# A change to a kernel

A Trainium2 kernel in Tile. Each change is traced through the code before it is run; then its result is given, and at the end why.

## The inputs

From the reference program:

~~~python
D_MODEL = 1024
BATCH = 1
SEQ = 1024
DEPTH = 1
DSA_PATTERNS = ((128, 1), (512, 4), (2048, 16))
DSA_GROUPS = 3
DSA_HEADS = 8
DSA_HEAD_DIM = 64
DSA_WIDTH = DSA_HEADS * DSA_HEAD_DIM
DSA_BLOCK = 128
ROPE_THETA = 10000.0
GDN_HEADS = 8
GDN_KEY_DIM = 64
GDN_VAL_DIM = 64
GDN_K_WIDTH = GDN_HEADS * GDN_KEY_DIM
GDN_V_WIDTH = GDN_HEADS * GDN_VAL_DIM
GDN_CONV = 4
GDN_CHUNK = 64
NORM_EPS = 1e-6
IN_SIZES = (
    DSA_GROUPS * 3 * DSA_WIDTH,
    DSA_WIDTH,
    2 * GDN_K_WIDTH + GDN_V_WIDTH,
    GDN_V_WIDTH,
    GDN_HEADS,
    GDN_HEADS,
    D_MODEL,
    D_MODEL,
)
IN_WIDTH = sum(IN_SIZES)
kernel_name = 'hybrid_dilated_attn_gated_deltanet_block'
_drawn_inputs = setup_inputs
def setup_inputs(seed: int = 0) -> dict:
    key = jax.random.key(seed)
    ks = jax.random.split(key, 12)
    f32 = jnp.float32
    x = jax.random.normal(ks[0], (BATCH, SEQ, D_MODEL), f32)
    norm_w = 1.0 + 0.05 * jax.random.normal(ks[1], (DEPTH, D_MODEL), f32)
    w_in = jax.random.normal(ks[2], (DEPTH, D_MODEL, IN_WIDTH), f32) * D_MODEL ** -0.5
    conv_w = jax.random.normal(ks[3], (DEPTH, GDN_CONV, 2 * GDN_K_WIDTH + GDN_V_WIDTH), f32) * GDN_CONV ** -0.5
    a_log = jnp.log(jax.random.uniform(ks[4], (DEPTH, GDN_HEADS), f32, 1.0, 16.0))
    dt_bias = 0.5 * jax.random.normal(ks[5], (DEPTH, GDN_HEADS), f32)
    gdn_norm_w = 1.0 + 0.05 * jax.random.normal(ks[6], (DEPTH, GDN_VAL_DIM), f32)
    w_up_a = jax.random.normal(ks[7], (DEPTH, DSA_WIDTH, D_MODEL), f32) * DSA_WIDTH ** -0.5
    w_up_b = jax.random.normal(ks[8], (DEPTH, GDN_V_WIDTH, D_MODEL), f32) * GDN_V_WIDTH ** -0.5
    w_out = jax.random.normal(ks[9], (DEPTH, D_MODEL, D_MODEL), f32) * D_MODEL ** -0.5
    final_norm_w = 1.0 + 0.05 * jax.random.normal(ks[10], (D_MODEL,), f32)
    return {'x': x, 'norm_w': norm_w, 'w_in': w_in, 'conv_w': conv_w, 'a_log': a_log,
            'dt_bias': dt_bias, 'gdn_norm_w': gdn_norm_w, 'w_up_a': w_up_a, 'w_up_b': w_up_b,
            'w_out': w_out, 'final_norm_w': final_norm_w}
def setup_inputs(seed=0):
    import zlib
    import numpy as np
    out = dict(_drawn_inputs(seed))
    spreads = {}
    factors = {'gdn_norm_w': 3.654}
    for name, (base, spread) in spreads.items():
        noise = np.random.default_rng([zlib.crc32(name.encode()), seed]).standard_normal(out[name].shape)
        drawn = base * np.exp(spread * noise) if base else spread * noise
        out[name] = jnp.asarray(drawn.astype(out[name].dtype))
    for name, factor in factors.items():
        out[name] = (out[name] * factor).astype(out[name].dtype)
    return out
~~~

## The kernel

This version passes the check below. Parts that the changes do not touch are left out, as marked.

~~~python
from contextlib import ExitStack
from itertools import zip_longest
import numpy as np
import concourse.bass as bass
import concourse.tile as tile
from concourse import mybir
from concourse._compat import with_exitstack
F32 = mybir.dt.float32
F16 = mybir.dt.float16
BF16 = mybir.dt.bfloat16
AF = mybir.ActivationFunctionType
ALU = mybir.AluOpType
AX = mybir.AxisListType
PSUM = bass.MemoryType.PSUM
S = 1024
D = 1024
KT = 8
EPS = 1e-6
H_SCALE = 16.0
W_SCALE = 256.0
P_SCALE = 1.0 / (H_SCALE * W_SCALE)
NEG = -1.0e30
U_ATT = 0
U_GDN = 18
U_Z = 24
U_GATE = 28
def att_unit(g, hs, what):
    return U_ATT + (g * 2 + hs) * 3 + what
def gdn_unit(hb, what):
    return U_GDN + hb * 3 + what
RUNS = 32
RUNS7 = 28
SEVENS = ([att_unit(g, hs, w) for g in (1, 0) for hs in range(2) for w in range(2)]
          + [U_GATE + i for i in (0, 6, 7)] + [U_Z + i for i in range(4)])
SOLVE_LATER = 1500
SILU = ((1, 2), (0, 0), (1, 0))
ATT_LEAD = 4
ATT_PACE = (2, 2, 1)
ATT_PACE_LAST = (2, 1, 1)
V_LAG = 14
K_LAG = 4
Q_LAG = (10, 4)
PACE = (4, 3)
UW_LAG = (8, 10, 6)
OB_LAG = 12
ZS = 1
SCAN_LEAD = 6
OG = 2
TURN_LAG = 16
SUMS_AT = (4, 36, 68, 100)
MERGE_TICKS = 5
V_GAP = 8
GM_LAG = 2
PG_LAG = 20
WO_FIRST = 14
WO_LAG = 24
SIG_AHEAD = 2
PAIR_TICKS = 4
M_LAG = 12
@with_exitstack
def hybrid_block(ctx: ExitStack, tc: tile.TileContext, A):
    nc = tc.nc
    V, SC, PE, GP = nc.vector, nc.scalar, nc.tensor, nc.gpsimd
    def STT(out, in0, scalar, in1, op0, op1, eng=None):
        (eng or V).scalar_tensor_tensor(out, in0, scalar, in1, op0=op0, op1=op1)
    def TT(out, in0, in1, op, eng=None):
        (eng or V).tensor_tensor(out, in0, in1, op)
    ctx.enter_context(tc.manual_schedule(engines={nc.tensor.engine}))
    base = ctx.enter_context(tc.tile_pool(name="base", bufs=1))
    ps = ctx.enter_context(tc.tile_pool(name="ps", bufs=1, space=PSUM))
    def bank(tag, bufs):
        return ps.tile([128, 512], F32, name=f"ps_{tag}", tag=tag, bufs=bufs)
    start = [ctx.enter_context(ExitStack()) for _ in range(2)]
    wst = ctx.enter_context(tc.tile_pool(name="wst", bufs=1))
    sp = start[0].enter_context(tc.tile_pool(name="start", bufs=1))
    spr = start[1].enter_context(tc.tile_pool(name="startr", bufs=1, side="right"))
    xt = sp.tile([128, 4, D], F32, name="xt")
    xs = {i: spr.tile([128, KT, 256], F32, name=f"xs{i}") for i in (2, 3)}
    nwr = spr.tile([128, D], F32, name="nwr")
    def load_xt(t, c):
        cs = slice(512 * c, 512 * c + 512)
        nc.sync.dma_start(out=xt[:, t, cs], in_=A["x"][t * 128:t * 128 + 128, cs])
    def load_x(i):
        for c in range(2):
            nc.sync.dma_start(out=xs[i][:, 4 * c:4 * c + 4], in_=A["xT"][i - 2, :, 4 * c:4 * c + 4])
    for c in range(2):
        load_xt(0, c)
    nc.sync.dma_start(out=nwr, in_=A["nwr"])
    cons = base.tile([128, A["cons"].shape[1]], F32, name="cons")
    nc.sync.dma_start(out=cons[:, :128 + KT], in_=A["cons"][:, :128 + KT])
    off = [0]
    def part(n):
        off[0] += n
        return cons[:, off[0] - n:off[0]]
    ident = part(128)
    normw = part(KT)
    later = part(128)
    upto = part(128)
    ones = part(128)
    half_ind = part(2)
    upto64 = part(64)
    hide64 = part(64)
    convw = part(48).rearrange("p (c j) -> p c j", j=4)
    alog = part(8)
    dtb = part(8)
    gnw = part(1)
    hide_b = base.tile([128, 64], BF16, name="hide_b")
    ident_b = base.tile([128, 128], BF16, name="ident_b")
    cw = base.tile([128, 12, 4], F32, name="cw")
    epsc = base.tile([128, 1], F32, name="epsc")
    V.memset(epsc, EPS)
    onec = base.tile([128, 1], F32, name="onec")
    V.memset(onec, 1.0)
# ... lines 114 to 116 left out
    V.tensor_scalar(nw16, normw, H_SCALE, None, op0=ALU.mult)
    first = base.tile([128, 1], F32, name="first")
    SC.activation(first, epsc, AF.Sqrt)
# ... lines 120 to 125 left out
        st = wst.tile([128, 4, n], F32, name="wstage", tag="wstage", bufs=2)
# ... lines 127 to 130 left out
    def w_lo(st, hi, lo, c):
        STT(lo[:, 4 * c:4 * c + 4], st, W_SCALE, hi[:, 4 * c:4 * c + 4], ALU.mult, ALU.subtract)
    def w_tile(n):
        return wst.tile([128, KT, 256], F16, name=n, tag=n, bufs=2)
# ... lines 135 to 149 left out
    def proj(w, ct, hf, out):
        hi, lo = w
        p = bank("mm", 3)
# ... lines 153 to 232 left out
    class Seven:
# ... lines 234 to 242 left out
                    st = wst.tile([128, 4, 256], F32, name="wstage", tag="wstage", bufs=2)
# ... lines 244 to 247 left out
        def split(self, n):
# ... lines 249 to 253 left out
            for b, name in enumerate(self.PAIRS[n]):
                if name not in self.part:
# ... lines 256 to 258 left out
                    in_turn(V.tensor_tensor(self.part[name], self.part[x], self.part[y], ALU.add))
                in_turn(SC.activation(t[:, b, 0], self.part[name], AF.Copy, scale=W_SCALE))
                STT(t[:, b, 1], self.part[name], W_SCALE, t[:, b, 0], ALU.mult, ALU.subtract)
# ... lines 262 to 278 left out
    def seven_products(blocks, out, product=by_channel):
        x, q = bank("mm", 3), bank("mm", 3)
# ... lines 281 to 285 left out
        def copy(dst, src):
            with tc.high_priority():
                SC.copy(dst, src)
        y, rest = [], []
        def seed_y():
            y.append(bank("mm", 3))
            copy(y[0], x)
        def keep():
            rest.append(wst.tile([128, 512], F32, name="x7", tag="x7", bufs=1))
            copy(rest[0], q)
        yield from step(0, x, seed_y, True)
        yield from step(1, q, keep, True)
        yield from step(2, x, lambda: copy(q, x))
# ... lines 299 to 321 left out
    def rstd(i, acc):
        pr = bank("G", 2)
# ... lines 324 to 327 left out
        SC.activation(r, pr[:, 0:2], AF.Sqrt, bias=epsc, scale=1.0 / D)
        V.reciprocal(r, r)
        TT(diag, ident[:, None, :].to_broadcast([128, 2, 128]), r[:, :, None].to_broadcast([128, 2, 128]), ALU.mult)
    def spread(i):
        pb = bank("G", 2)
        PE.matmul(pb[:, :256], lhsT=ones, rhs=diag.rearrange("p a b -> p (a b)"), start=True, stop=True)
        return pb
    def scale_x(i, pb, c, eng=None):
        for k in range(4 * c, 4 * c + 4):
            x = xs[i][:, k]
            STT(x, x, nw16[:, k:k + 1], pb[:, :256], ALU.mult, ALU.mult, eng)
    def split_h(i, c, n=4):
        for k in range(4 * c, 4 * c + 4, n):
            x, hl = xs[i][:, k:k + n], [h[:, k:k + n, i * 256:i * 256 + 256] for h in (h_hi, h_lo)]
            SC.copy(hl[0], x)
# ... lines 343 to 347 left out
    def rstd_rows(t):
# ... lines 349 to 352 left out
        SC.activation(s0, s0, AF.Identity, bias=epsc, scale=1.0 / D)
        SC.activation(s1, s1, AF.Sqrt, bias=s0, scale=1.0 / D)
        V.reciprocal(s1, s1)
    def scale_rows(t):
        for c in range(2):
            x, n = xt[:, t, 512 * c:512 * c + 512], nwr[:, 512 * c:512 * c + 512]
            STT(x, x, ss[:, 2 * t + 1:2 * t + 2], n, ALU.mult, ALU.mult)
    def turn_rows(t):
        pts = [bank("G", 2), bank("G", 2)]
# ... lines 362 to 364 left out
    def split_rows(t, pts, cs=(0, 1)):
        for c in cs:
# ... lines 367 to 369 left out
            STT(lo, p, H_SCALE, hi, ALU.mult, ALU.subtract)
# ... lines 371 to 390 left out
    qk = [[bank("mm", 3), bank("mm", 3)], [bank("S", 2), bank("S", 2)]]
    ss = base.tile([128, 8], F32, name="ss0")
    with tc.manual_schedule(engines={nc.vector.engine, nc.scalar.engine}):
# ... lines 394 to 398 left out
        V.tensor_scalar(wq[0][:, 0:4], stage[0], W_SCALE, None, op0=ALU.mult)
# ... lines 400 to 451 left out
        V.tensor_copy(hide_b, hide64)
        V.tensor_copy(ident_b, ident)
        V.tensor_scalar(cw, convw, 0.5 * P_SCALE, None, op0=ALU.mult)
        q = [bank("mm", 3), bank("O", 1)]
# ... lines 456 to 476 left out
    def rope_evict(p, ct, offset=None, rest=None):
        with tc.high_priority(offset=offset):
            x = rp.tile([128, 512], F32, name="rx", tag="rx", bufs=3)
            if rest is None:
                SC.copy(x, p)
            else:
                STT(x, p, -1.0, rest, ALU.mult, ALU.subtract)
        return x
    def rope_half(g, pt, hf, ab, offset=0):
        d = DIL[g]
        ts = slice(hf * 512, hf * 512 + 512)
        with tc.high_priority(offset=offset):
            cos, sin = tabs[:, 0, ts], tabs[:, 1, ts]
            for n, (u, v, op) in (("A", (0, 1, ALU.subtract)), ("B", (1, 0, ALU.add))):
# ... lines 491 to 500 left out
                SC.copy(dst[0], ov)
# ... lines 502 to 532 left out
    def rope_first(g, ws, pieces):
# ... lines 534 to 539 left out
        ab = [q, [bank("S", 2), bank("S", 2)]]
# ... lines 541 to 564 left out
    def v_unit(g, tiles):
# ... lines 566 to 569 left out
        def gen(w):
            wh, wl = w
            Vh, Vl = start()
            for jj in range(4):
                p = bank("mm", 3)
                for u in range(2):
                    j = 2 * jj + u
                    for i, _ in enumerate(mm3_steps(
                            p[:, u * 256:u * 256 + 256], (lambda k: tok(g, h_hi, k, j), lambda k: tok(g, h_lo, k, j)),
                            (lambda k: wh[:, k], lambda k: wl[:, k]), first=(u == 0))):
                        if u == 1 and i == KT - 1:
                            with tc.high_priority():
# ... lines 582 to 584 left out
                                STT(vl, p, H_SCALE * P_SCALE, vh, ALU.mult, ALU.subtract)
                        if i % 2:
                            yield
        def gen7(w):
            vs = start()
            def out(c, hf, p, rest):
# ... lines 591 to 594 left out
                with tc.high_priority():
                    if rest is not None:
                        rest = rest.rearrange("p (i c) -> p i c", c=128)
                        x = rp.tile([128, 4, 128], F32, name="vx", tag="ro", bufs=2)
                        STT(x, p, -1.0, rest, ALU.mult, ALU.subtract)
                        p = x
                    SC.activation(vh, p, AF.Copy, scale=H_SCALE * P_SCALE)
                    STT(vl, p, H_SCALE * P_SCALE, vh, ALU.mult, ALU.subtract)
# ... lines 603 to 605 left out
    def att_run(g, hs, ts, pace):
# ... lines 607 to 619 left out
        def scores(s):
            j, par = steps[s]
            kb = blocks(j)
            nk = len(kb)
# ... lines 624 to 627 left out
            psc = bank("S", 2)
            ks = slice(kb[0] * 128, kb[0] * 128 + 128 * nk)
# ... lines 630 to 639 left out
            for u in range(2):
                hd = 2 * u + par
                with tc.high_priority():
                    V.tensor_tensor_reduce(P[:, u, :128 * nk], psc[:, u * 256:u * 256 + 128 * nk], mask,
                                           -cexp, -NEG, ALU.add, ALU.min, accum_out=osb[:, 256 + hd:257 + hd])
            for u in range(2):
                hd = 2 * u + par
                SC.activation(P[:, u, :128 * nk], P[:, u, :128 * nk], AF.Exp, bias=osb[:, 256 + hd:257 + hd],
                              scale=-1.0, accum_out=osb[:, 260 + hd:261 + hd])
        def turn(s):
            nk = len(blocks(steps[s][0]))
            P = Ps.pop(s)
            pt = bank("G", 2)
# ... lines 653 to 659 left out
            with tc.high_priority():
                SC.copy(th[:, :n], pt[:, :n])
                TT(tl[:, :n], pt[:, :n], th[:, :n], ALU.subtract)
            ths[s] = th, tl
        def values(s):
            j, par = steps[s]
            kb = blocks(j)
            nk = len(kb)
            th, tl = ths.pop(s)
            if par == 0:
                pos[j] = bank("O", 1)
            po = pos[j]
            for u in range(2):
# ... lines 673 to 675 left out
                for i, b in enumerate(kb):
# ... lines 677 to 686 left out
            SC.copy(osb[:, :256], po[:, :256])
# ... lines 688 to 705 left out
    def combine(hs, j, osb):
# ... lines 707 to 711 left out
        V.tensor_copy(md[:, 0], osb[:, 256:264])
        V.tensor_copy(md[:, 1:3], og[:, :, 256:264])
# ... lines 714 to 719 left out
        SC.activation(f, sml, AF.Exp, scale=-1.0)
# ... lines 721 to 723 left out
        V.reciprocal(mx[:, 2], mx[:, 1])
        STT(f, f, 1.0 / H_SCALE, mx[:, 2:3].to_broadcast([128, 3, 4]), ALU.mult, ALU.mult)
# ... lines 726 to 732 left out
        def turn_out():
            pt = bank("G", 2)
            for c in range(2):
                PE.transpose(pt[:, c * 128:c * 128 + 128], acc[:, c * 128:c * 128 + 128], ident)
            SC.copy(acc, pt[:, :256])
# ... lines 738 to 744 left out
    STT(wbas[:, :, 16:32], wba, W_SCALE, wbas[:, :, 0:16], ALU.mult, ALU.subtract)
# ... lines 746 to 763 left out
    def gate_spill(br, dt, hf, p, rest=None):
# ... lines 765 to 767 left out
        if rest is not None:
            STT(t, p, -1.0, rest, ALU.mult, ALU.subtract)
            p = t
        SC.activation(t, p, AF.Tanh, scale=0.5 * P_SCALE)
        eng = nc.scalar if (br, dt // 2) > ("b", 0) else nc.sync
        eng.dma_start(out=gsp[br, dt][:, hf * 512:hf * 512 + 512], in_=t)
    def quarter_of(k0, t0):
        return [lambda k, x=x: x[:, k0 + k, t0:t0 + 512] for x in (h_hi, h_lo)]
    mov7.update({n: quarter_of(*q) for n, q in ((0, (0, 0)), (3, (4, 0)), (6, (4, 512)))})
    mov7.update({n: [lambda k, x=x: x[:, k] for x in tl] for n, tl in sums.items()})
    def sums_of_h(k):
        x = {}
        for i in range(2):
            for j in range(2):
                x[i, j] = rp.tile([128, 512], F32, name="hx", tag=f"rt{j + 1}" if i == 0 else "ro", bufs=1 if i == 0 else 2)
                ts = slice(512 * j, 512 * j + 512)
                in_turn(V.tensor_tensor(x[i, j], h_hi[:, 4 * i + k, ts], h_lo[:, 4 * i + k, ts], ALU.add))
        TT(x[0, 0], x[0, 0], x[0, 1], ALU.subtract)
        TT(x[0, 1], x[1, 1], x[0, 1], ALU.subtract)
        STT(x[1, 1], x[1, 1], -1.0, x[0, 0], ALU.mult, ALU.subtract)
        STT(x[1, 0], x[1, 1], -1.0, x[1, 0], ALU.mult, ALU.subtract)
        for n, t in ((4, x[0, 0]), (1, x[0, 1]), (2, x[1, 1]), (5, x[1, 0])):
            hi, lo = [y[:, k] for y in sums[n]]
            SC.copy(hi, t)
            TT(lo, t, hi, ALU.subtract)
    sets = [(g, hs) for g in (2, 1, 0) for hs in range(2)]
    tiles = {}
# ... lines 795 to 828 left out
    def conv_unit(hb, what, dst_of, then=None):
        def gen(w):
            for c in range(2):
# ... lines 832 to 834 left out
                for hf in range(2):
                    def take(p):
                        with tc.high_priority():
                            xc = pp_.tile([128, 515], F32, name="xc", tag="xc", bufs=2)
                            if hf == 0:
                                V.memset(xc[:, 0:3], 0.0)
                            else:
                                V.tensor_copy(xc[:, 0:3], last[0][:, 512:515])
                            SC.copy(xc[:, 3:515], p)
                            a = pp_.tile([128, 512], F32, name="ca", tag="ca", bufs=2)
                            SC.activation(a, p, AF.Copy, scale=cw[:, cidx, 3:4])
                            for j in (2, 1, 0):
                                STT(a, xc[:, j:j + 512], cw[:, cidx, j:j + 1], a, ALU.mult, ALU.add)
# ... lines 848 to 855 left out
                            else:
                                th = pp_.tile([128, 512], F32, name="cth", tag="cth", bufs=1)
                                SC.activation(th, a, AF.Tanh)
                                for d, of in parts:
                                    STT(d, of(th), 1.0, of(a), ALU.add, ALU.mult)
# ... lines 861 to 865 left out
    def by_chunk(dst, x, hbs=(0, 1)):
        for hb in hbs:
            for b in range(2):
                r = slice(64 * b, 64 * b + 64)
                V.tensor_copy(dst[r, :, b ^ hb], x[r, :, 4 * hb:4 * hb + 4])
    for hb in range(2):
        conv_unit(hb, 1, lambda c, hb=hb: kT[2 * hb + c])
# ... lines 873 to 875 left out
    pba = bank("O", 1)
# ... lines 877 to 886 left out
    STT(ba, pv[:, :, 0:16], P_SCALE, ba, ALU.mult, ALU.add)
# ... lines 888 to 891 left out
    V.tensor_scalar(beta, beta, 1.0, None, op0=ALU.add)
    V.reciprocal(beta, beta)
    TT(gg, ba[:, :, 8:16], dtb[:, None, :].to_broadcast([128, 8, 8]), ALU.add)
    STT(tmpa, gg, -1.0, gg, ALU.mult, ALU.max)
    SC.activation(tmpa, tmpa, AF.Exp, scale=-1.0)
    SC.activation(tmpa, tmpa, AF.Ln, bias=onec)
    STT(gg, gg, 0.0, tmpa, ALU.max, ALU.add)
    ea = pp_.tile([128, 8], F32, name="ea")
    SC.activation(ea, alog, AF.Exp)
    STT(gg, gg, -1.0, ea[:, None, :].to_broadcast([128, 8, 8]), ALU.mult, ALU.mult)
# ... lines 902 to 906 left out
    for c2 in range(2):
        V.tensor_scalar(gx[:, :, c2], gg, half_ind[:, c2:c2 + 1], None, op0=ALU.mult)
    def over_chunks():
        pg = bank("G", 2)
# ... lines 911 to 918 left out
        SC.copy(hi4, pg[:, 192:256].rearrange("p (a t h) -> p a t h", a=2, t=8))
# ... lines 920 to 932 left out
    gs = gs_.enter_context(tc.tile_pool(name="gsmall", bufs=1, side="right"))
    gctx = ctx.enter_context(ExitStack())
    gp = gctx.enter_context(tc.tile_pool(name="gdn", bufs=1, side="right"))
    p2_ = pctx.enter_context(tc.tile_pool(name="gpre2", bufs=1))
# ... lines 937 to 939 left out
    for hb in range(2):
# ... lines 941 to 951 left out
    kss = gs.tile([128, 8, 4], F32, name="kss")
    rk = gs.tile([128, 8, 8], F32, name="rk")
    rq = gs.tile([128, 8, 8], F32, name="rq")
    brk = gs.tile([128, 8, 8], F32, name="brk")
    bgk = gs.tile([128, 8, 8], F32, name="bgk")
    rqs = gs.tile([128, 8, 2, 4], F32, name="rqs")
    def rnorm(dst, ssum, post):
        SC.activation(ssum, ssum, AF.Sqrt, bias=epsc)
        V.reciprocal(dst, ssum)
        if post != 1.0:
            V.tensor_scalar(dst, dst, post, None, op0=ALU.mult)
    def heads_h2(x):
        return x.rearrange("p t (q e) -> p t e q", e=2)
    def decay(hb):
        gh = heads_h2(gg[:, :, 4 * hb:4 * hb + 4])
        for t in range(8):
            if hb == 0 and t < 2:
                if t == 0:
                    room = wst.tile([128, 512], F32, name="x7", tag="x7", bufs=1)
                gm = room[:, 256 * t:256 * t + 256].rearrange("p (e q i) -> p e q i", e=2, q=2)
            else:
                gm = p2_.tile([128, 2, 2, 64], F32, name="gm", tag="gm", bufs=2)
            TT(gm, bc(gh[:, t], 64), upto64[:, None, None, :].to_broadcast([128, 2, 2, 64]), ALU.mult)
            if t == 0:
                feed.tick(GM_LAG)
            p = bank("G", 2)
            PE.matmul(p[:, :256], lhsT=later, rhs=gm.rearrange("p a b c -> p (a b c)"), start=True, stop=False)
            PE.matmul(p[:, :256], lhsT=ident_b, rhs=hide_b[:, None, :].to_broadcast([128, 4, 64]),
                      start=False, stop=True)
            SC.activation(E[hb][:, t].rearrange("p a b c -> p (a b c)"), p[:, :256], AF.Exp)
            feed.tick(2)
    kd_d = tc.dram_tile([8, 128, 8, 64], F32, name="kd_d")
    def key_rows(hb, g):
        return qT[2 * hb + g].rearrange("p s i -> p (s i)").rearrange("p (t h c) -> p t h c", t=4, c=64)
    def keep_keys(hb, t0, p):
        with tc.high_priority():
            SC.copy(key_rows(hb, t0 // 4)[:, t0 % 4:t0 % 4 + 2], p.rearrange("p (t h c) -> p t h c", t=2, c=64))
    def spill_keys(hb):
        hs = slice(4 * hb, 4 * hb + 4)
        for g in range(2):
            ts = slice(4 * g, 4 * g + 4)
            k = key_rows(hb, g)
            kd = p2_.tile([128, 4, 4, 64], F32, name="kd", tag="T1p", bufs=1)
            TT(kd, k, bc(eGl[:, ts, hs], 64), ALU.mult)
            nc.sync.dma_start(out=kd_d[ts, :, hs].rearrange("t p h c -> p t h c"), in_=kd)
            TT(k, k, bc(bgk[:, ts, hs], 64), ALU.mult)
            nc.sync.dma_start(out=kb_d[hb][:, ts], in_=k)
    def sumsq(hb, src, dst, take=None):
        for t0 in range(0, 8, 2):
            p = bank("S", 2)
            for t in (0, 1):
                for c in range(2):
                    o = (2 * t + c) * 128
                    PE.transpose(p[:, o:o + 128],
                                 src[2 * hb + c][:, 2 * (t0 + t):2 * (t0 + t) + 2].rearrange("p c i -> p (c i)"), ident)
            if take:
                take(hb, t0, p)
            with tc.high_priority():
                SC.activation(p, p, AF.Square)
                V.tensor_reduce(dst[:, t0:t0 + 2], p.rearrange("p (t h c) -> p t h c", t=2, c=64), AX.X, ALU.add)
# ... lines 1012 to 1018 stand in the diff
                        rows = slice(64 * h2, 64 * h2 + 64)
                        ch = 2 * (t0 + tt) + c2
                        o = (tt * 2 + c) * 64
                        PE.matmul(ps2[h2][64 * c2:64 * c2 + 64, o:o + 64], lhsT=kT[2 * hb + c][rows, ch],
                                  rhs=src[2 * hb + c][rows, ch], start=(tt == 0 and c == 0), stop=True,
                                  skip_group_check=True)
            for h2 in range(2):
                fl = lambda x: x[:, t0:t0 + 4, h2].rearrange("p t q i -> p t (q i)")
                with tc.high_priority():
                    TT(fl(dst), ps2[h2].rearrange("p (t m) -> p t m", t=4), fl(E[hb]), ALU.mult)
            feed.tick(PAIR_TICKS)
    def keys_side(hb):
        hsl = slice(4 * hb, 4 * hb + 4)
        sumsq(hb, kT, kss, keep_keys)
        rnorm(rk[:, :, hsl], kss, 1.0)
        TT(brk[:, :, hsl], rk[:, :, hsl], beta[:, :, hsl], ALU.mult)
        TT(bgk[:, :, hsl], brk[:, :, hsl], eG[:, :, hsl], ALU.mult)
        pack = p2_.tile([128, 2, 8, 4], F32, name="pack", tag="pack", bufs=2)
        packs.append(pack[:, 0].rearrange("p t h -> p (t h)"))
        for i, x in enumerate((brk, rk)):
            V.tensor_copy(pack[:, i].rearrange("p t (e q) -> p t e q", e=2), heads_h2(x[:, :, hsl]))
        pairs(hb, kT, MT[hb])
        spill_keys(hb)
        m_d = tc.dram_tile([4, 32, 32, 32], F32, name=f"m_d{hb}")
        for kb in range(4):
            b = kb % 2
            nc.sync.dma_start(out=m_d[kb].rearrange("n j i -> j n i"),
                              in_=MT[hb][32 * kb:32 * kb + 32].rearrange("p t e q i -> p (t e q) i")[:, :, 32 * b:32 * b + 32])
        feed.tick(4)
        pp = bank("G", 2)
        PE.transpose(pp[0:64, 0:128], pack.rearrange("p a t h -> p (a t h)"), ident)
        packT = p2_.tile([64, 128], F32, name="packT", tag="packT", bufs=1)
        SC.copy(packT, pp[0:64, 0:128])
        sc_d = tc.dram_tile([2, 4, 32, 32], F32, name=f"sc_d{hb}")
        for i in range(2):
            nc.sync.dma_start(out=sc_d[i].rearrange("k n i -> n k i"),
                              in_=packT[32 * i:32 * i + 32].rearrange("p (k i) -> p k i", i=32))
        bsc = p2_.tile([128, 2, 32], F32, name="bsc", tag="bsc", bufs=2)
        nc.sync.dma_start(out=bsc, in_=sc_d.rearrange("a k n i -> (k n) a i"))
        return m_d, bsc
    def solve(hb, m_d, bsc):
        As = p2_.tile([128, 32, 32], F32, name="As", tag="As", bufs=1)
        nc.sync.dma_start(out=As.rearrange("p j i -> p (j i)"), in_=m_d.rearrange("k n j i -> (k n) (j i)"))
        TT(As, As, bsc[:, 0, None, :].to_broadcast([128, 32, 32]), ALU.mult)
        TT(As, As, bsc[:, 1, :, None].to_broadcast([128, 32, 32]), ALU.mult)
        X = p2_.tile([128, 32, 32], F32, name="X", tag="X", bufs=1)
        GP.memset(X, 0.0)
        GP.memset(X.rearrange("p a b -> p (a b)")[:, ::33], 1.0)
        for k in range(31):
            n = 31 - k
            tmp = p2_.tile([128, 256], F32, name="stmp", tag="stmp", bufs=1)
            tv = tmp[:, :(k + 1) * n].rearrange("p (a b) -> p a b", b=n)
            TT(tv, As[:, k:k + 1, k + 1:].to_broadcast([128, k + 1, n]),
               X[:, :k + 1, k:k + 1].to_broadcast([128, k + 1, n]), ALU.mult)
            TT(X[:, :k + 1, k + 1:], X[:, :k + 1, k + 1:], tv, ALU.subtract)
        TT(X, X, bsc[:, 1, None, :].to_broadcast([128, 32, 32]), ALU.mult)
        T1 = p2_.tile([128, 32, 32], F32, name="T1", tag="As", bufs=1)
        V.tensor_scalar(T1, X.rearrange("p j i -> p i j"), -1.0, None, op0=ALU.mult)
        u_d = tc.dram_tile([4, 32, 32, 32], F32, name=f"u_d{hb}")
        t_d = tc.dram_tile([4, 32, 32, 32], F32, name=f"t_d{hb}")
        nc.sync.dma_start(out=u_d.rearrange("k n j i -> (k n) (j i)"), in_=X.rearrange("p j i -> p (j i)"))
        nc.sync.dma_start(out=t_d.rearrange("k n j i -> (k n) (j i)"), in_=T1.rearrange("p j i -> p (j i)"))
        U = MT[hb]
        T1p = p2_.tile([128, 8, 4, 32], F32, name="T1p", tag="T1p", bufs=1)
        for kb in range(4):
            b = kb % 2
            if b == 0:
                nc.sync.dma_start(out=T1p[32 * kb:32 * kb + 32].rearrange("p t h j -> p (t h) j"),
                                  in_=t_d[kb].rearrange("n i j -> i n j"))
            nc.sync.dma_start(out=U[32 * kb:32 * kb + 32].rearrange("p t e q i -> p (t e q) i")[:, :, 32 * b:32 * b + 32],
                              in_=u_d[kb].rearrange("n j i -> j n i"))
        return T1p
    def merge(hb, T1p, bsp):
        U = MT[hb]
        flat = U.rearrange("p t e q i -> p (t e q) i")
        def left(g):
            py = bank("S", 2)
            Y = p2_.tile([128, 16, 32], F32, name="Y", tag="rv", bufs=3)
            for n in range(16):
                for c2 in range(2):
                    r = 64 * c2
                    PE.matmul(py[r + 32:r + 64, n * 32:n * 32 + 32], lhsT=flat[r:r + 32, 16 * g + n, 32:64],
                              rhs=T1p[r:r + 32, 4 * g + n // 4, n % 4], start=(n == 0), stop=True,
                              skip_group_check=True)
                    yield
            for c2 in range(2):
                r = slice(64 * c2 + 32, 64 * c2 + 64)
                with tc.high_priority():
# ... lines 1107 to 1113 stand in the diff
                    PE.matmul(pu[r:r + 32, n * 32:n * 32 + 32], lhsT=Y[r + 32:r + 64, n],
                              rhs=flat[r + 32:r + 64, 16 * g + n, 32:64], start=(n == 0), stop=True,
                              skip_group_check=True)
                    yield
            for c2 in range(2):
                r = slice(64 * c2, 64 * c2 + 32)
                with tc.high_priority():
                    SC.copy(flat[r, 16 * g:16 * g + 16, 32:64], pu[r].rearrange("p (n i) -> p n i", i=32))
        Ys = {}
        for _ in left(0):
            pass
        feed.tick(MERGE_TICKS)
        for _ in zip_longest(left(1), right(0)):
            pass
        feed.tick(MERGE_TICKS)
        for _ in right(1):
            pass
    def state_parts(hb):
# ... lines 1132 to 1139 stand in the diff
        loads = [load(g) for g in range(1 + hb)]
        yield
        for g in range(2):
            if g and not hb:
                loads.append(load(g))
                feed.tick(UW_LAG[0])
            rv, kb = loads[g]
            ts = slice(4 * g, 4 * g + 4)
            pu, pw = [[bank(n, 2), bank(n, 2)] for n in "GS"]
            for n in range(8):
                t, q, o = n // 2, n % 2, n * 64
                for x in range(2):
                    for r, e in ((0, 0), (1, 1), (0, 1), (1, 0)):
                        rs = slice(64 * r, 64 * r + 64)
                        Ub = MT[hb][rs, 4 * g + t, e, q]
                        if x == 0:
                            b = 64 * (r ^ e)
                            PE.matmul(pu[r][b:b + 64, o:o + 64], lhsT=Ub, rhs=rv[rs, t, 2 * q + e], start=(n == 0),
                                      stop=True, skip_group_check=True)
                        else:
                            b = 64 * e
                            PE.matmul(pw[r][b:b + 64, o:o + 64], lhsT=kb[rs, t, 2 * q + e], rhs=Ub, start=(n == 0),
                                      stop=True, skip_group_check=True)
            for x, ps2 in enumerate((pu, pw)):
                for r in range(2):
# ... lines 1165 to 1171 stand in the diff
                        for b in range(2):
                            nc.sync.dma_start(out=u_d[ts, 64 * r:64 * r + 64, c2, b ^ r].rearrange("t p q i -> p t q i"),
                                              in_=uw[64 * b:64 * b + 64])
            yield
    def values(hb):
        def then(c, vT):
            h0 = 4 * hb + 2 * c
            def turn(t0):
                p = bank("O", 1)
                for tt in range(4):
                    PE.transpose(p[:, tt * 128:tt * 128 + 128],
                                 vT[:, 2 * (t0 + tt):2 * (t0 + tt) + 2].rearrange("p c i -> p (c i)"), ident)
                rv = p2_.tile([128, 4, 2, 64], F32, name="rv", tag="rv", bufs=3)
                with tc.high_priority():
                    TT(rv, p.rearrange("p (t h v) -> p t h v", t=4, v=64),
                       bc(beta[:, t0:t0 + 4, h0:h0 + 2], 64), ALU.mult)
                nc.sync.dma_start(out=rv_d[t0:t0 + 4, :, h0:h0 + 2].rearrange("t p h v -> p t h v"), in_=rv)
            feed.later(V_LAG, lambda: turn(0))
            feed.later(V_LAG + V_GAP, lambda: turn(4))
        conv_unit(hb, 2, lambda c: p2_.tile([128, 16, 64], F32, name="vT", tag="vT", bufs=2), then)
    for hb in range(2):
        values(hb)
        gate_unit(3 + hb, gate_spill)
    for hb in range(2):
        conv_unit(hb, 0, lambda c, hb=hb: qT[2 * hb + c],
                  lambda c, q, hb=hb: nc.sync.dma_start(out=q_d[2 * hb + c], in_=q))
    gate_unit(5, gate_spill)
    side, solved, packs = [], [], []
    for hb in range(2):
        decay(hb)
        side.append(keys_side(hb))
        with tc.high_priority(offset=-SOLVE_LATER):
            solved.append(solve(hb, *side[hb]))
    feed.until(("gdn", 1, 2))
    feed.tick(M_LAG)
    osp = {}
    zs = {}
    late = []
    def z_unit(br, u, take):
        def gen(w):
            def out(c, hf, p, rest):
                with tc.high_priority():
                    take(br, 2 * u + c, hf, p, rest)
            yield from seven_products(w, out)
        feed.add(("z", br, u), Seven(U_Z + 2 * (br == "b") + u), gen)
    def z_silu(out, p, rest):
        if rest is not None:
            STT(out, p, -1.0, rest, ALU.mult, ALU.subtract)
            p = out
        SC.activation(out, p, AF.Silu, scale=P_SCALE)
    def z_now(br, ct, hf, p, rest):
        ts = slice(hf * 512, hf * 512 + 512)
        gate = late[0].tile([128, 512], F32, name="zs", tag="zs", bufs=ZS)
        z_silu(gate, p, rest)
        oa = late[0].tile([128, 512], F32, name="oa", tag="oa", bufs=2)
        nc.sync.dma_start(out=oa, in_=oa_d[ct, :, ts])
        STT(gate, gate, H_SCALE, oa, ALU.mult, ALU.mult)
        if (br, ct) not in osp:
            osp[br, ct] = late[1].tile([128, 2, S], F16, name=f"os{br}{ct}", tag=f"os{br}{ct}", bufs=1)
        n = osp[br, ct]
        SC.copy(n[:, 0, ts], gate)
# ... lines 1233 to 1262 left out
    def split_wo(kk):
        b11, b12, b21, b22 = wos[kk]
        def put(n, x):
            hi, lo = [y(kk) for y in wo7[n]]
            in_turn(SC.activation(hi, x, AF.Copy, scale=W_SCALE))
            STT(lo, x, W_SCALE, hi, ALU.mult, ALU.subtract)
        put(0, b11)
        in_turn(V.tensor_tensor(b11, b11, b12, ALU.subtract))
# ... lines 1271 to 1274 left out
        STT(b22, b22, -1.0, b11, ALU.mult, ALU.subtract)
        put(2, b22)
        put(3, b21)
        STT(b21, b22, -1.0, b21, ALU.mult, ALU.subtract)
# ... lines 1279 to 1281 left out
    def m_parts(k, hf):
# ... lines 1283 to 1287 left out
        def put(n, y):
            hi, lo = [m7[hf][n][:, l, kk].rearrange("p (a i) -> p a i", a=2) for l in range(2)]
            in_turn(SC.activation(hi, y, AF.Copy, scale=M_SCALE))
            STT(lo, y, M_SCALE, hi, ALU.mult, ALU.subtract)
# ... lines 1292 to 1308 left out
    def up_unit(u):
        def gen(w):
            wh, wl = w
            for c in range(2):
                dt = 2 * u + c
                cs = slice(c * 128, c * 128 + 128)
                load_sig(dt + SIG_AHEAD)
                if c == 0 and u < 3:
                    feed.later(WO_LAG, lambda: split_wo(u + 1))
                for hf in range(2):
                    ts = slice(hf * 512, hf * 512 + 512)
                    for bi, br in enumerate("ab"):
                        p = bank("S", 2) if bi == 0 else bank("mm", 3)
                        for i, _ in enumerate(mm3_steps(
                                p, (lambda k: wh[:, k, cs], lambda k: wl[:, k, cs]),
                                (lambda k: osp[br, k - 4 * bi][:, 0, ts], lambda k: osp[br, k - 4 * bi][:, 1, ts]),
                                ks=range(4 * bi, 4 * bi + 4))):
                            if i == 3:
                                with tc.high_priority():
                                    STT(sig[br, dt][:, ts], sig[br, dt][:, ts], 1.0, p, ALU.add, ALU.mult)
                            if i == 3 and bi:
                                m = sig["a", dt][:, ts]
                                TT(m, m, sig["b", dt][:, ts], ALU.add)
                                if hf == 0:
                                    with tc.high_priority():
                                        m_parts(dt, 0)
                            yield
        feed.add(("up", u), Normal(A["w_up"][u]), gen)
    for u in range(4):
        up_unit(u)
    def spill(hb):
        for t0 in (0, 4):
            nc.sync.dma_start(out=a_d[hb][:, t0:t0 + 4],
                              in_=E[hb][:, t0:t0 + 4].rearrange("p t e q i -> p t (e q i)"))
    def state_side(hb):
        parts = state_parts(hb)
        next(parts)
        merge(hb, solved[hb], packs[hb])
        feed.tick(UW_LAG[1])
        for _ in parts:
            feed.tick(UW_LAG[2])
    state_side(0)
    for hb in range(2):
        feed.until(("gdn", hb, 0))
        feed.tick(Q_LAG[hb])
        pairs(hb, qT, E[hb])
        spill(hb)
        sumsq(hb, qT, rq[:, :, 4 * hb:4 * hb + 4])
        if hb == 0:
            state_side(1)
    feed.until(("gate", 5))
    assert not feed.late
    pctx.close()
    fp = ctx.enter_context(tc.tile_pool(name="fin", bufs=1))
    late.append(fp)
    gpool[:] = fp, "gst", 2
    gctx.close()
    cctx = ctx.enter_context(ExitStack())
    cp = cctx.enter_context(tc.tile_pool(name="chain", bufs=1, side="right"))
    fpb = ctx.enter_context(tc.tile_pool(name="finb", bufs=1))
    late.append(fpb)
    oss = gs.tile([128, 8, 8], F32, name="oss")
    def hv(x):
        return x.rearrange("p (h v) -> p h v", v=64)
    def rows(b):
        return slice(64 * b, 64 * b + 64)
# ... lines 1375 to 1381 stand in the diff
        at = cp.tile([128, 2, 2, 2, 64], F32, name="at", tag="at", bufs=2)
        kdec = cp.tile([128, 8, 64], F32, name="kdec", tag="kdec", bufs=2)
        qt = cp.tile([128, 4, 2, 64], F32, name="qt", tag="qt", bufs=2)
        vn = cp.tile([128, 2, 2, 2, 64], F32, name="vn", tag="vn", bufs=2)
        if t == 0:
            nc.sync.dma_start(out=vn[:, 0], in_=u_d[0][:, 0])
        nc.sync.dma_start(out=kdec, in_=kd_d[t])
        nc.sync.dma_start(out=wt, in_=w_d[t].rearrange("b p c i -> p b c i"))
        nc.sync.dma_start(out=qt, in_=q_d[:, :, 2 * t:2 * t + 2].rearrange("c p s i -> p c s i"))
        nc.sync.dma_start(out=un, in_=u_d[t])
        for hb in range(2):
            nc.sync.dma_start(out=at[:, hb].rearrange("p e q i -> p (e q i)"), in_=a_d[hb][:, t])
        if t == 0:
            ob = cp.tile([128, 8, 8, 64], F32, name="ob")
        for c2 in range(2):
            ch = 2 * t + c2
            ov = ob[:, t, 4 * c2:4 * c2 + 4]
            if ch:
                pwq = [bank("S", 2), bank("S", 2)]
                for i in range(2):
                    for q in range(2):
                        for e, hb in ((0, 0), (1, 1), (0, 1), (1, 0)):
                            b, c, o = c2 ^ hb, 2 * hb + q, (2 * i + q) * 64
                            src = qt[rows(e), c, b] if i else wt[rows(e), c2, c]
                            PE.matmul(pwq[e][rows(b), o:o + 64], lhsT=src, rhs=Sb[rows(e), c],
                                      start=(i == 0 and q == 0), stop=True, skip_group_check=True)
                with tc.high_priority():
                    for e in range(2):
                        TT(vn[:, c2, e], un[:, c2, e], hv(pwq[e][:, :128]), ALU.subtract)
                ev = eGs[:, t, c2]
                for e in range(2):
                    TT(ov[:, e::2], hv(pwq[e][:, 128:256]), bc(ev[:, e::2], 64), ALU.mult)
                TT(Sb, Sb, bc(dec[:, t, c2], 64), ALU.mult)
            else:
                GP.memset(ov, 0.0)
                feed.tick(SCAN_LEAD)
            feed.tick(PACE[0])
            pS = [bank("G", 2), bank("G", 2)]
            for q in range(2):
                for hb, e in ((0, 0), (1, 1), (0, 1), (1, 0)):
                    r, c = rows(c2 ^ hb), 2 * hb + q
                    PE.matmul(pS[hb][rows(e), q * 64:q * 64 + 64], lhsT=kdec[r, 2 * c + e], rhs=vn[r, c2, e, q],
                              start=(q == 0), stop=True, skip_group_check=True)
            with tc.high_priority():
                for hb in range(2):
                    sv = Sb[:, 2 * hb:2 * hb + 2]
                    TT(sv, sv, hv(pS[hb][:, :128]), ALU.add)
            feed.tick(PACE[1])
        po = bank("G", 2)
        for c2 in range(2):
            for n, (hb, j) in enumerate(order):
                r, o = rows(c2 ^ hb), (4 * c2 + j) * 64
                PE.matmul(po[r, o:o + 64], lhsT=at[r, hb, j % 2, j // 2], rhs=vn[r, c2, j % 2, j // 2],
                          start=(c2 == 0 and n < 2), stop=True, skip_group_check=True)
        obt = ob[:, t]
        TT(obt, obt, hv(po), ALU.add)
        sq = cp.tile([128, 8, 64], F32, name="sq", tag="sq", bufs=1)
# ... lines 1439 to 1450 stand in the diff
    for ct in range(4):
        for hf in range(2):
            ts = slice(hf * 512, hf * 512 + 512)
            ps2 = [bank("G", 2), bank("S", 2)]
            hb, h0 = ct // 2, ct % 2 * 2
            for t in range(4):
                for b in range(2):
                    c2 = b ^ hb
                    PE.transpose(ps2[b][:, 64 * t:64 * t + 64],
                                 ob[rows(b), 4 * hf + t, 4 * c2 + h0:4 * c2 + h0 + 2].rearrange("p h v -> p (h v)"),
                                 ident[rows(b), rows(b)])
            zv = zs[ct][:, ts].rearrange("p (t c i) -> p t c i", c=2, i=64)
            for b in range(2):
                zc = zv[:, :, b ^ hb]
                STT(zc, ps2[b][:, :256].rearrange("p (t i) -> p t i", i=64), gnw, zc, ALU.mult, ALU.mult)
            if ("b", ct) not in osp:
                osp["b", ct] = fpb.tile([128, 2, S], F16, name=f"osb{ct}", tag="oTb", bufs=5)
            n = osp["b", ct]
            sc = H_SCALE
            SC.activation(n[:, 0, ts], zs[ct][:, ts], AF.Copy, scale=sc)
            STT(n[:, 1, ts], zs[ct][:, ts], sc, n[:, 0, ts], ALU.mult, ALU.subtract)
            feed.tick(2)
    feed.until(("gate", 6))
    feed.tick(1)
    cctx.close()
    gs_.close()
    sums_.close()
    fp2 = ctx.enter_context(tc.tile_pool(name="fin2", bufs=1))
    late.append(fp2)
    load_wo(0)
    feed.later(WO_FIRST, lambda: split_wo(0))
    for dt in range(SIG_AHEAD):
        load_sig(dt)
    room = [base.tile([128, KT, S], F16, name=f"m{n}", tag=f"h_{n}").rearrange("p k s -> p (k s)") for n in ("hi", "lo")]
    m7.append([room[n // 4][:, 2048 * (n % 4):2048 * (n % 4) + 2048].rearrange("p (l k i) -> p l k i", l=2, i=256)
               for n in range(7)])
    for n in range(7):
        wo7[n] = []
        for i, l in enumerate("hl"):
            if n == 5:
                t = [late[0].tile([128, 512], F32, name=f"wo5{l}{b}", tag=("gst", "oa")[i], bufs=2).bitcast(F16)
                     .rearrange("p (k n) -> p k n", n=512) for b in range(2)]
                wo7[n].append(lambda k, t=t: t[k // 2][:, k % 2])
                continue
            if (n, l) == (6, "l"):
                t = late[1].tile([128, 2, S], F16, name="wo6l", tag="oTb", bufs=5)
                t = t.rearrange("p a b -> p (a b)").rearrange("p (k n) -> p k n", n=512)
            else:
                t = fp2.tile([128, 4, 512], F16, name=f"wo{n}{l}")
            wo7[n].append(lambda k, t=t: t[:, k])
    feed.until(("up", 3))
    feed.flush()
    m7.append([late[1].tile([128, 2, S], F16, name=f"mb{n}", tag=f"osa{n}" if n < 4 else "oTb",
                            bufs=1 if n < 4 else 5).rearrange("p l (k i) -> p l k i", i=256) for n in range(7)])
    fw = fp2.tile([128, D], F32, name="fw")
    nc.sync.dma_start(out=fw, in_=A["fnw"])
    class Tokens:
        def __init__(self, t):
            self.t, self.tk, self.n = t, slice(t * 128, t * 128 + 128), 0
            self.x = token_tile("xr", ("sgb", "sgc")[t % 2])
            nc.sync.dma_start(out=self.x, in_=A["x"][self.tk])
            self.ss = fp2.tile([128, 4], F32, name="ss", tag="ss", bufs=4)
        def add(self, p, cs, sign=1.0):
            STT(self.x[:, cs], p, sign * P_SCALE, self.x[:, cs], ALU.mult, ALU.add)
# ... lines 1515 to 1521 left out
        def norm(self):
            SC.activation(self.ss[:, 2:3], self.ss[:, 0:1], AF.Sqrt, bias=epsc, scale=1.0 / D)
            V.reciprocal(self.ss[:, 3:4], self.ss[:, 2:3])
            return self.ss[:, 3:4]
        def finish(self):
            r = self.norm()
            STT(self.x, self.x, r, fw, ALU.mult, ALU.mult)
            nc.sync.dma_start(out=A["out"][self.tk], in_=self.x)
    for pair in range(4):
        hf, ps_ = pair // 2, slice(pair % 2 * 128, pair % 2 * 128 + 128)
        rows_ = [Tokens(2 * pair + i) for i in range(2)]
        x, q, y = [bank(*b) for b in ((("G", 2), ("G", 2), ("mm", 3)), (("mm", 3),) * 3)[pair % 2]]
# ... lines 1534 to 1539 left out
        with tc.high_priority():
            product(0, x, True)
            SC.copy(y, x)
# ... lines 1543 to 1546 left out
        with tc.high_priority():
# ... lines 1548 to 1550 left out
            SC.copy(q, x)
# ... lines 1552 to 1570 left out
        if pair == 3:
# ... lines 1572 to 1580 left out
            V.tensor_scalar(o[:, :640], o[:, :640], r, None, op0=ALU.mult)
# ... lines 1582 to 1587 left out
    same = (p[:, None] // 64) == (p[None, :] // 64)
# ... lines 1589 to 1620 left out
    for hb in range(2):
# ... lines 1622 to 1676 left out
~~~

## The check

Each version is built for the chip and then run in the instruction-level simulator with its race detector on. The run must end, and the outputs must be finite and agree with the reference within bounds. A version can fail by a data race, a semaphore race, a deadlock, NaN or inf, wrong values, a read of memory that it has not written, or a refusal by the build. The simulator fills memory that was never written with NaN and refuses most reads of bytes that still belong to an earlier tile. Tile gives a tile its slot at its first write; tiles of one tag take their slots in the order in which the code first writes them, while other ready work may be reordered; a deadlock over slots is found when the kernel is built.

## Change 1, to the kernel above

~~~diff
--- before.py
+++ after.py
@@ -1012,7 +1012,7 @@
             feed.tick(2)
     def pairs(hb, src, dst):
         for t0 in (0, 4):
-            ps2 = [bank(n, 2) for n in ("GG", "SS")[t0 // 4]]
+            ps2 = [bank(n, 2) for n in ("SS", "GG")[t0 // 4]]
             for tt in range(4):
                 for c in range(2):
                     for h2, c2 in ((0, 0), (1, 1), (0, 1), (1, 0)):
@@ -1107,7 +1107,7 @@
                     TT(Y[r], py[r].rearrange("p (n i) -> p n i", i=32), bc(bsp[r, 16 * g:16 * g + 16], 32), ALU.mult)
             Ys[g] = Y
         def right(g):
-            pu, Y = bank("O", 1), Ys[g]
+            pu, Y = bank("G", 2), Ys[g]
             for n in range(16):
                 for c2 in range(2):
                     r = 64 * c2
@@ -1132,8 +1132,8 @@
         def load(g):
             ts = slice(4 * g, 4 * g + 4)
             rv = p2_.tile([128, 4, 4, 64], F32, name="rvt", tag="vT", bufs=2)
-            tag = ("As", "X")[g] if hb else "vT"
-            kb = p2_.tile([128, 4, 4, 64], F32, name="kbt", tag=tag, bufs=1 if hb else 2)
+            tag = (("vT", "T1p"), ("As", "X"))[hb][g]
+            kb = p2_.tile([128, 4, 4, 64], F32, name="kbt", tag=tag, bufs=2 if tag == "vT" else 1)
             nc.sync.dma_start(out=rv, in_=rv_d[ts, :, 4 * hb:4 * hb + 4].rearrange("t p h v -> p t h v"))
             nc.sync.dma_start(out=kb, in_=kb_d[hb][:, ts])
             return rv, kb
@@ -1165,7 +1165,7 @@
                     c2 = r ^ hb
                     uw = p2_.tile([128, 4, 2, 64], F32, name="uw", tag="rv", bufs=3)
                     with tc.high_priority():
-                        SC.copy(uw, ps2[r].rearrange("p (t q i) -> p t q i", q=2, i=64))
+                        (SC.copy if x else V.tensor_copy)(uw, ps2[r].rearrange("p (t q i) -> p t q i", q=2, i=64))
                     if x:
                         nc.sync.dma_start(out=w_d[ts, c2, :, 2 * hb:2 * hb + 2].rearrange("t p q i -> p t q i"), in_=uw)
                     else:
@@ -1375,7 +1375,7 @@
     order = [(hb, j) for j in range(4) for hb in range(2)]
     for t in range(8):
         if t == 1:
-            rnorm(rq, rq, 0.125)
+            V.tensor_scalar(rq, rq, 64.0 * EPS, 64.0 * EPS * EPS, op0=ALU.mult, op1=ALU.add)
             by_chunk(rqs, rq)
         un = cp.tile([128, 2, 2, 2, 64], F32, name="un", tag="un", bufs=2)
         wt = cp.tile([128, 2, 4, 64], F32, name="wt", tag="wt", bufs=2)
@@ -1439,12 +1439,9 @@
         SC.activation(sq, obt, AF.Square)
         V.tensor_reduce(oss[:, t], sq, AX.X, ALU.add)
     fac = gs.tile([128, 8, 8], F32, name="fac")
-    rqf = rqs.rearrange("p t c h -> p t (c h)")
-    TT(fac, rqf, rqf, ALU.mult)
-    STT(fac, fac, 1.0 / 64.0, oss, ALU.mult, ALU.mult)
-    SC.activation(fac, fac, AF.Sqrt, bias=epsc)
+    STT(fac, oss, 1.0 / 64.0, rqs.rearrange("p t c h -> p t (c h)"), ALU.mult, ALU.add)
+    SC.activation(fac, fac, AF.Sqrt)
     V.reciprocal(fac, fac)
-    TT(fac, fac, rqf, ALU.mult)
     for t in range(8):
         TT(ob[:, t], ob[:, t], bc(fac[:, t], 64), ALU.mult)
     feed.tick(OB_LAG)
~~~

### Trace

1. The hunks in order.
 - `pairs`: the bank pair for `t0 = 0` becomes two `S` banks and for `t0 = 4` two `G` banks (they were G, then S).
 - `merge.right`: `pu` moves from tag `O` (1 bank) to tag `G` (2 banks).
 - `state_parts.load`: for `hb = 0, g = 1` tile `kbt` moves from tag `vT` (2 slots) to tag `T1p` (1 slot). For `hb = 0, g = 0` it stays in `vT`, and for `hb = 1` it stays in `As`/`X`.
 - `state_parts` eviction: `uw` of the u side (`x = 0`) is copied by VectorE instead of ScalarE.
 - At `t == 1`: `rnorm(rq, rq, 0.125)` becomes one `tensor_scalar` on `rq`.
 - `fac`: five operations become an STT, a Sqrt without `bias=epsc`, and a reciprocal.

2. `pairs`. Could swapping the banks make a wait that nothing ends? With `t0 = 0`, both S banks are written by the 32 matmuls of `tt = 0..3`, `c = 0..1` and four (h2, c2) pairs. They are then read by the two `TT(fl(dst), ps2[h2]...)` before `feed.tick(PAIR_TICKS)`. No tick lies between the first matmul and the last read, so no feed unit allocates a bank in the middle. Before it, `sumsq` uses S one bank at a time, and each is ended by its `tensor_reduce`. With `t0 = 4` the G pair runs the same way, and `pp = bank("G", 2)` follows it. Columns reach `(3*2+1)*64+64 = 512`, one bank. The swap closes.

3. `merge.right`. The matmuls write partitions 0-31 and 64-95 of `pu`, columns up to `15*32+32 = 512`. Each c2 has its own `start=(n == 0)`. The Trainium skill's PSUM page says that clearing is per bank and 32-partition quadrant, so the two groups do not disturb each other. In `zip_longest(left(1), right(0))`, left holds an S bank and right a G bank, with no tick in between. `SC.copy(flat[...], pu[r]...)` reads only the written quadrants and releases the bank. The later `pu` pair of `state_parts` takes G after that. This closes.

4. `load`, size first. `kbt` is `[128, 4, 4, 64]` F32, 4096 bytes per partition. The `T1p` tile is `[128, 8, 4, 32]` F32, also 4096, and `kd` under tag `T1p` is the same. The slot does not grow, and `bufs` is 1 for every user. No space question arises.

5. The sequence of first writes under tag `T1p`, in code order. The loop `for hb in range(2): decay(hb); side.append(keys_side(hb)); ... solved.append(solve(hb, *side[hb]))` runs for both values before `state_side(0)`.
 - (a) `kd` of hb 0, g 0, and (b) `kd` of hb 0, g 1, from `spill_keys(0)`.
 - (c) `T1p` of `solve(0)`, filled by DMA from `t_d`.
 - (d), (e) `kd` of hb 1, g 0 and 1.
 - (f) `T1p` of `solve(1)`.
 - (g) new: `kbt` of hb 0, g 1, from `loads.append(load(g))` inside `state_side(0)`.

6. Does the sequence up to (f) end by itself? (c) is last read by `left(1)` of `merge(0)`, `rhs=T1p[r:r + 32, ...]`. (d) therefore waits for that matmul. `merge(0)` needs `MT[0]` and the `T1p` of `solve(0)`, and neither depends on (d). So (c) is released, (d) and (e) go through their TT and DMA, and (f) takes the slot. That part was present before the change and has a way out.

7. When is (f) released? Its readers are the `left` matmuls of `merge(1, solved[1], packs[1])`, called only in `state_side(1)`. That call stands at `if hb == 0: state_side(1)`, after `state_side(0)` has returned and after `pairs(0, qT, E[0])`. So (f) keeps the only slot until the PE runs `left(1)` of `merge(1)`.

8. What needs (g)? In `state_side(0)`, `for _ in parts` runs g = 1, where `PE.matmul(pw[r]..., lhsT=kb[rs, t, 2 * q + e], rhs=Ub...)` reads it. The DMA `out=kb, in_=kb_d[hb][:, ts]` is its first write and needs the slot, which (f) holds. Tiles of one tag are first written in code order, so (g) cannot take the slot ahead of (f), however late `high_priority(offset=-SOLVE_LATER)` pushes the solve.

9. Could the PE run `merge(1)` first? `ctx.enter_context(tc.manual_schedule(engines={nc.tensor.engine}))` puts the PE under manual scheduling, so its matmuls follow the written order, and the `pw` matmuls of hb 0, g 1 come before those of `merge(1)`. The banks give the same answer without that: `py = bank("S", 2)` of `merge(1)` comes after the `pw` S pair of g = 1, and that pair is not finished without (g). The circle is: `pw` matmuls of hb 0, g 1 wait for `kbt`; `kbt` waits for the release of (f); the release waits for `merge(1)` matmuls; these stand behind the `pw` matmuls. Nothing printed breaks it.

10. Was there such a circle before? Then (g) took a `vT` slot, whose earlier holders in the printed lines were the value tiles and `rvt`/`kbt` of g = 0. These are read by the g = 0 matmuls ahead of it on the PE. The new tag introduces the circle.

11. The hb = 1 half: `kbt` takes `As` and `X`, whose last holders are `T1` and `X` of `solve(1)`, read by the DMAs to `t_d` and `u_d`. Those depend only on PE work that stands in the written order ahead of the matmuls that read these `kbt`. No circle there.

12. `uw` eviction. VectorE reads one fp32 PSUM bank and writes fp32 SBUF, one PSUM input, legal. The slot of tag `rv` and its DMA reader are unchanged. This closes.

13. `fac`. Let s be the sum of squares in `rq`, o be `oss`, and e be EPS. Formerly r = 0.125/sqrt(s+e) and fac = r/sqrt(r²o/64+e) = 1/sqrt(o/64 + e/r²), where e/r² = 64e(s+e). The new `rq` is 64e·s + 64e², the same number. `by_chunk` then spreads it. The Sqrt argument is at least 64e², positive. `rqf` has no further use in the printed lines, so the algebra closes.

14. Weighing: the banks, the copy and the norm algebra hold. The `T1p` circle does not depend on timing, and slot allocation meets it while building, before any value exists. The forecast is a deadlock over the single `T1p` slot.

Verdict before the run: it deadlocks (chance of passing: 4 in 100).

### Result

The version deadlocked.

~~~text
DeadlockException: Deadlock detected!
Tile rvt_10184 (needed by I-10186, InstDMACopy from kernel.py::1137) is waiting for a slot of tag 'vT' of pool 'gpre2' (bufs=2); all of that tag's slots are held by rvt_10180, rvt_9744.
Tile wstage_10324 (needed by I-10325, InstDMACopy from kernel.py::245) is waiting for a slot of tag 'wstage' (without tag= or offset=, a tile's tag is its name) of pool 'wst' (bufs=2); all of that tag's slots are held by wstage_9955, wstage_9957.
Tile kbt_9745 (needed by I-9747, InstDMACopy from kernel.py::1138) is waiting for a slot of tag 'T1p' of pool 'gpre2' (bufs=1); all of that tag's slots are held by T1p_9071.
If the tiles on a line above must be live at the same time, raise bufs= for their tag or give some of them another tag.
  line 1670, in kernel: with tile.TileContext(nc) as tc:
~~~

## Trying a fix

Steps 7 to 9 found it: `kbt_9745` (line 1138) is `kbt` of hb 0, g 1, and `T1p_9071` is the tile of `solve(1)` holding the one `T1p` slot. The tag choice in `load` must name slots whose release does not wait for a reader of the moved tile; `vT` does.

~~~diff
--- before.py
+++ after.py
@@ -1133,5 +1133,5 @@
             ts = slice(4 * g, 4 * g + 4)
             rv = p2_.tile([128, 4, 4, 64], F32, name="rvt", tag="vT", bufs=2)
-            tag = (("vT", "T1p"), ("As", "X"))[hb][g]
+            tag = ("As", "X")[g] if hb else "vT"
             kb = p2_.tile([128, 4, 4, 64], F32, name="kbt", tag=tag, bufs=2 if tag == "vT" else 1)
             nc.sync.dma_start(out=rv, in_=rv_d[ts, :, 4 * hb:4 * hb + 4].rearrange("t p h v -> p t h v"))
~~~

The `rvt` and `kbt` of hb 0, g 1 take the two `vT` slots, released by the g 0 matmuls that stand earlier on the PE, so nothing waits for `merge(1)`. The `wstage` and `rvt_10184` lines should go with the circle. The bank swaps, the VectorE copy and the norm algebra stay and get their first run, so a fault hidden in them remains the risk. The traced order of banks makes that small. Chance of passing: 90 in 100.

The patched version passed the check.

The pass confirms that the single `T1p` slot was the fault, and all three waits of the message are gone. The patch cures it by restoring the old tag for that one tile; the other hunks ran together, none tested alone, and the patched version was not run on a chip. Given up is that hunk's separate slot: the g = 1 `kbt` load must again wait for a `vT` slot. No other printed place needs mending.

## Why change 1 failed

The rule that decides the case is the check's: tiles of one tag are first written in code order. The kernel's `tc.manual_schedule` adds the written order of the PE. Before the change, the g = 1 `rvt` and `kbt` took the two `vT` slots last held by the g = 0 pair, whose readers stand earlier on the PE, so the second `solve` tile was not in their way.

On a chip. The build stops while the instructions are being ordered, so no program exists and nothing reaches a chip.

The trace in hindsight. The forecast was right, and by the real cause; steps 5 to 9, which decide it, hold. Step 10 is wrong in one place: of the value tiles and the g = 0 `rvt`/`kbt` it says "These are read by the g = 0 matmuls". The value tiles are read by the `PE.transpose` in `turn`; the g = 0 matmuls read the g = 0 `rvt` and `kbt`. The conclusion stands, since those two are the last holders. Recounted: 4 × 4 × 64 × 4 and 8 × 4 × 32 × 4 are both 4096 bytes, and the `pairs` columns end at 448 + 64 = 512.

The patched version keeps the bank swap, the `G` bank in `right`, the VectorE copy and the new norm formula. Together they pass the check, in agreement with steps 2, 3, 12 and 13.

To carry over. When a tile is moved to another tag, list that tag's first writes in code order and find the earlier tiles that must be released before the moved tile gets a slot. Check that no such release waits for a reader of the moved tile, whether through a manually ordered engine, through data or through another slot. The order of first writes behind the moved tile changes too, so give the later tiles of the tag the same check.
